# A change to a kernel

A Trainium2 kernel in raw Bass. Each change is traced through the code before it is run; then its result is given, and at the end why.

## The inputs

From the reference program:

~~~python
D_MODEL = 1024
BATCH = 1
SEQ = 1024
DEPTH = 1
DEC_BATCH = 1
DEC_SEQ = 64
PAST_LEN = 512
CHUNK = 64
Q_BLOCK = 128
H_FOX = 8
HD_FOX = 64
D_FOX = H_FOX * HD_FOX
D_CONV = 512
CONV_WIDTH = 31
CONV_STATE = CONV_WIDTH - 1
H_MEM = 4
HD_MEM = 128
D_MEM = H_MEM * HD_MEM
N_MEM = 256
N_BRANCH = 3
PEER_HEADS = 8
PEER_NKEYS = 128
PEER_N = PEER_NKEYS * PEER_NKEYS
PEER_DK = 256
PEER_TOPK = 16
PEER_TOK_BLOCK = 128
EPS = 1e-6
OFF_Q = 0
OFF_K = OFF_Q + D_FOX
OFF_V = OFF_K + D_FOX
OFF_F = OFF_V + D_FOX
OFF_GLU = OFF_F + H_FOX
OFF_MQ = OFF_GLU + 2 * D_CONV
OFF_G = OFF_MQ + D_MEM
IN_COLS = OFF_G + N_BRANCH * D_MODEL
kernel_name = 'fox_conformer_memory_peer_stream_step'
_drawn_inputs = setup_inputs
def setup_inputs(seed: int = 0) -> dict:
    key = jax.random.key(seed)
    ks = iter(jax.random.split(key, 40))
    def nrm(shape, scale):
        return jax.random.normal(next(ks), shape, jnp.float32) * scale
    def gain(shape):
        return 1.0 + nrm(shape, 0.05)
    L = DEPTH
    return {
        'x_prompt': nrm((BATCH, SEQ, D_MODEL), 1.0),
        'x_sample': nrm((DEC_BATCH, DEC_SEQ, D_MODEL), 1.0),
        'mem_prompt': nrm((BATCH, N_MEM, D_MODEL), 1.0),
        'cache_fox_k': nrm((L, DEC_BATCH, PAST_LEN, H_FOX, HD_FOX), 1.0),
        'cache_fox_v': nrm((L, DEC_BATCH, PAST_LEN, H_FOX, HD_FOX), 1.0),
        'cache_fox_logf': jax.nn.log_sigmoid(2.5 + nrm((L, DEC_BATCH, PAST_LEN, H_FOX), 0.5)),
        'cache_conv': nrm((L, DEC_BATCH, CONV_STATE, D_CONV), 0.5),
        'cache_mem_k': nrm((L, DEC_BATCH, N_MEM, H_MEM, HD_MEM), 1.0),
        'cache_mem_v': nrm((L, DEC_BATCH, N_MEM, H_MEM, HD_MEM), 1.0),
        'norm1_w': gain((L, D_MODEL)),
        'w_in': nrm((L, D_MODEL, IN_COLS), D_MODEL ** -0.5),
        'b_forget': 2.5 + nrm((L, H_FOX), 0.5),
        'fox_q_norm': gain((L, HD_FOX)),
        'fox_k_norm': gain((L, HD_FOX)),
        'w_fox_o': nrm((L, D_FOX, D_MODEL), D_FOX ** -0.5),
        'w_dw': nrm((L, CONV_WIDTH, D_CONV), CONV_WIDTH ** -0.5),
        'b_dw': nrm((L, D_CONV), 0.02),
        'conv_ln_w': gain((L, D_CONV)),
        'conv_ln_b': nrm((L, D_CONV), 0.02),
        'w_conv_o': nrm((L, D_CONV, D_MODEL), D_CONV ** -0.5),
        'mem_norm_w': gain((L, D_MODEL)),
        'w_mem_kv': nrm((L, D_MODEL, 2 * D_MEM), D_MODEL ** -0.5),
        'mem_q_norm': gain((L, HD_MEM)),
        'mem_k_norm': gain((L, HD_MEM)),
        'w_mem_o': nrm((L, D_MEM, D_MODEL), D_MEM ** -0.5),
        'w_out': nrm((L, D_MODEL, D_MODEL), D_MODEL ** -0.5),
        'norm2_w': gain((L, D_MODEL)),
        'peer_w_q': nrm((L, D_MODEL, PEER_HEADS * PEER_DK), D_MODEL ** -0.5),
        'peer_keys1': nrm((L, PEER_HEADS, PEER_NKEYS, PEER_DK // 2), (PEER_DK // 2) ** -0.5),
        'peer_keys2': nrm((L, PEER_HEADS, PEER_NKEYS, PEER_DK // 2), (PEER_DK // 2) ** -0.5),
        'peer_u': nrm((L, PEER_N, D_MODEL), D_MODEL ** -0.5),
        'peer_v': nrm((L, PEER_N, D_MODEL), 0.3),
    }
def setup_inputs(seed=0):
    import zlib
    import numpy as np
    out = dict(_drawn_inputs(seed))
    spreads = {}
    factors = {'cache_fox_logf': 21.532,
     'fox_q_norm': 4.113,
     'b_dw': 2.803,
     'conv_ln_b': 4.258,
     'mem_q_norm': 7.335}
    for name, (base, spread) in spreads.items():
        noise = np.random.default_rng([zlib.crc32(name.encode()), seed]).standard_normal(out[name].shape)
        drawn = base * np.exp(spread * noise) if base else spread * noise
        out[name] = __import__('jax').numpy.asarray(drawn.astype(out[name].dtype))
    for name, factor in factors.items():
        out[name] = (out[name] * factor).astype(out[name].dtype)
    return out
~~~

## The kernel

This version passes the check below. Parts that the changes do not touch are left out, as marked.

~~~python
from contextlib import ExitStack
import concourse.bass as bass
from concourse import mybir
F32 = mybir.dt.float32
F32R = mybir.dt.float32r
U32 = mybir.dt.uint32
ALU = mybir.AluOpType
ACT = mybir.ActivationFunctionType
AX = mybir.AxisListType.X
P = 128
D = 1024
KC = D // P
SEQ = 1024
NT = SEQ // P
SAM = 64
SAMPLE = NT
PAST = 512
TOK = SEQ + P
HF, DF = 8, 64
HM, DM = 4, 128
# ... lines 21 to 29 left out
C_GLU = 3 * HF * DF + HF
C_MQ = C_GLU + 2 * DC
C_G = C_MQ + HM * DM
GATES = 3 * D
S0 = 1
BANK = 512
# ... lines 36 to 50 left out
class Phase:
# ... lines 52 to 63 left out
    def sem(self, name, start=S0):
        sem = self.nc.alloc_semaphore(name=f"{self.tag}_{name}")
# ... lines 66 to 88 left out
NORMS = {"mk": DM, "q": DF, "k": DF, "mq": DM}
TURN_LAG = 2
Y_STORES = (("g3", 4), ("g4", 4), ("v", 5), ("g5", 6))
CACHED_RING = 3
# ... lines 93 to 110 left out
        before = groups[:i]
# ... lines 112 to 116 left out
def front(nc, io, scr, c, head_qT, head_kT):
    groups = front_groups()
    NB, XS, MEMS = 4, NT + 1 + NMEM // P, NMEM // P
    first = {name: next(g.i for g in groups if g.chunk == name) for name in IN_CHUNKS + ("f",)}
    last = {name: max(g.i for g in groups if g.chunk == name) for name in IN_CHUNKS + ("f",)}
    column = {"q": 0, "k": HF * DF, "v": 2 * HF * DF, "ga": C_GLU, "gb": C_GLU + DC, "mq": C_MQ}
    column.update({f"g{n}": C_G + n * BANK for n in range(GATES // BANK)})
    ROW_RING = 3
    with Phase(nc, "front") as p:
# ... lines 126 to 130 left out
        fw, fh, fl = p.sb("f_w", [P, KC, HF]), p.sb("f_upper", [P, KC, HF], F32R), p.sb("f_lower", [P, KC, HF], F32R)
# ... lines 132 to 145 left out
        bias = p.sb("forget_bias", [HF, 1])
        past = p.sb("past_logf", [P, PAST // P, HF])
        logf = p.sb("logf_rows", [P, NT + 1, HF])
# ... lines 149 to 151 left out
        logits, run = y[0:HF, 0, 0:SEQ + SAM], y[0:HF, 1, 0:SEQ + SAM]
        key_row = rows[0:HF].rearrange("p a n -> p (a n)")[:, 0:SEQ + SAM]
        junk = glu[:].rearrange("p a n -> p (a n)")
        ends = glu[0:HIST]
        zeros = junk[0:HF, 0:SEQ]
        past_T, suffix, ones = (kept[0:HF, k, :] for k in range(ROW_RING))
# ... lines 158 to 188 left out
        def turned_x(xi, part):
            if xi <= NT:
                return (xh if part == "upper" else xl)[:, :, xi * P:xi * P + TILE_ROWS[xi]]
            return (mh if part == "upper" else ml)[:, :, (xi - NT - 1) * P:(xi - NT) * P]
# ... lines 193 to 199 left out
        with nc.Block() as block:
            @block.sync
            def _(sp):
# ... lines 203 to 205 left out
                def load_w(ci):
# ... lines 207 to 209 left out
                    src = (io["w_mem_kv"][0, :, (name == "mv") * BANK:((name == "mv") + 1) * BANK] if name in ("mk", "mv")
                           else io["w_in"][0, :, column[name]:column[name] + BANK])
                    for k in range(KC):
                        sp.dma_start(raw[:, k, :], src[k * P:(k + 1) * P, :]).then_inc(s_raw[k], 16)
                def load_cached(i):
                    if i < PAST // P:
                        src = io["cache_fox_k"][0, 0, i * P:(i + 1) * P].rearrange("t h d -> t (h d)")
                    else:
                        src = io["cache_mem_k"][0, 0, (i - PAST // P) * P:(i - PAST // P + 1) * P].rearrange("t h d -> t (h d)")
                    sp.dma_start(cached[:, i % CACHED_RING, :], src).then_inc(s_cache[i % CACHED_RING], 16)
# ... lines 220 to 224 left out
                for name, src in (("mk", "mem_k_norm"), ("q", "fox_q_norm"), ("k", "fox_k_norm"), ("mq", "mem_q_norm")):
                    sp.dma_start(gains[name][:], io[src][0].partition_broadcast(P)).then_inc(s_gain, 16)
                sp.dma_start(past[:], io["cache_fox_logf"][0, 0].rearrange("(t p) h -> p t h", p=P)).then_inc(s_past, 16)
                sp.dma_start(bias[:], io["b_forget"][0].rearrange("(h o) -> h o", o=1)).then_inc(s_bias, 16)
                sp.dma_start(fw[:], io["w_in"][0, :, 3 * HF * DF:C_GLU].rearrange("(k p) n -> p k n", p=P)).then_inc(s_fw, 16)
# ... lines 230 to 232 left out
                def store(g):
                    if g.kind in ("copy", "gate"):
                        b = g.by_act % ROW_RING
                        sp.wait_ge(s_kept, S0 + g.kept + 1)
                        if g.chunk == "mv":
                            dst = mem_v[g.at]
                        elif g.chunk == "v":
                            dst = v_s if g.at == SAMPLE else v_p[g.at]
                        else:
                            n = int(g.chunk[1])
                            dst = scr["gates"][g.at, 0:g.rows, n * BANK:(n + 1) * BANK]
                        sp.dma_start(dst, kept[0:g.rows, b, :]).then_inc(s_kout[b], 16)
                    elif g.chunk in ("k", "mk"):
                        sp.wait_ge(s_norm, S0 + g.norm + 1)
                        dst = mem_k[g.at] if g.chunk == "mk" else k_s if g.at == SAMPLE else k_p[g.at]
                        sp.dma_start(dst, rows[0:g.rows, g.norm % ROW_RING, :]).then_inc(s_nout[g.norm % ROW_RING], 16)
                def store_turned(ti, dst, n, halves):
                    sp.wait_ge(s_turnk, S0 + ti + 1)
                    if halves:
                        for k in range(2):
                            sp.dma_start(dst[k::2].rearrange("h d t -> d h t"), stage[k * DF:(k + 1) * DF, ti % 2, :, 0:n]).then_inc(s_tout[ti % 2], 16)
                    else:
                        for k in range(2):
                            sp.dma_start(dst[2 * k:2 * k + 2].rearrange("h d t -> d h t"), stage[:, ti % 2, 2 * k:2 * k + 2, 0:n]).then_inc(s_tout[ti % 2], 16)
                def store_norm_turned(g):
                    t0 = g.at * P
                    if g.chunk == "mk":
                        dst = scr["mkT"][0, :, :, t0:t0 + P]
                    elif g.chunk == "mq":
                        dst = scr["mqT"][:, :, t0:t0 + g.rows]
                    elif g.chunk == "q":
                        dst = scr["qT"][:, 0:DF, t0:t0 + g.rows]
                    else:
                        at = SEQ + PAST if g.at == SAMPLE else t0
                        dst = scr["kT"][:, 0:DF, at:at + g.rows]
                    store_turned(turn_index[g.i], dst, g.rows, g.chunk in ("q", "k"))
# ... lines 269 to 357 left out
            def _(pe):
# ... lines 359 to 379 left out
                def group(g):
# ... lines 381 to 387 left out
                    for k in range(KC):
                        if g.i == first[g.chunk] and g.kind != "f":
                            pe.wait_ge(s_wl, S0 + KC * ci + k + 1)
                        for m, (xpart, part) in enumerate((("upper", "upper"), ("upper", "lower"), ("lower", "upper"))):
                            xs = xh if xpart == "upper" else xl
                            if g.kind in ("ga", "gb", "f"):
                                t0, n = SPANS[g.at]
                                w = (fh if part == "upper" else fl)[:, k, :] if g.kind == "f" else \
                                    (wh if part == "upper" else wl)[b][:, k, g.j * P:(g.j + 1) * P]
                                out = pC[0:HF if g.kind == "f" else P, bank, 0:n]
                                ins = pe.matmul(out, w, xs[:, k, t0:t0 + n], start=(k == 0 and m == 0), stop=(k == KC - 1 and m == 2))
                            else:
                                xi = NT + 1 + g.at if g.chunk in ("mk", "mv") else g.at
                                xs = turned_x(xi, xpart)
                                ins = pe.matmul(pC[0:g.rows, bank, :], xs[:, k, :], (wh if part == "upper" else wl)[b][:, k, :],
# ... lines 403 to 413 left out
                def turn_cached(i):
                    ti, src = MEMS + i, cached[:, i % CACHED_RING, :]
                    pe.wait_ge(s_cache[i % CACHED_RING], S0 + 16 * (i // CACHED_RING + 1))
                    pe.wait_ge(s_turnk, S0 + ti - 1)
                    for h in range(CT):
                        ins = pe.transpose(pT[:, turned_of(ti), h * P:(h + 1) * P], src[:, h * P:(h + 1) * P], c.ident[:])
# ... lines 420 to 427 left out
                for g in groups:
# ... lines 429 to 439 left out
                    if g.i == first["ga"]:
                        pe.wait_ge(s_past, S0 + 16)
                        for i in range(PAST // P):
                            ins = pe.transpose(pT[0:HF, 1, i * P:(i + 1) * P], past[:, i, :], c.ident[:])
                        ins.then_inc(s_pturn, 1)
                    if g.i == last["gb"]:
                        pe.wait_ge(s_logf, S0 + 1)
                        for t in range(NT + 1):
                            n = TILE_ROWS[t]
                            ins = pe.transpose(pT[0:n, 3, t * HF:(t + 1) * HF], logits[:, t * P:t * P + n], c.ident[0:HF, 0:HF])
# ... lines 450 to 461 left out
            def _(act):
# ... lines 463 to 469 left out
                def upper(xi):
# ... lines 471 to 473 left out
                    if xi + 2 < XS:
                        o = xi + 2
                        src = mem_x[o - NT - 1] if o > NT else x_p[o] if o < NT else io["x_sample"][0]
                        act.dma_start(x[o % 2][0:rows_of(o), :], src).then_inc(s_x[o % 2], 16)
                    for k in range(KC):
                        ins = act.activation(turned_x(xi, "upper")[:, k, :], pT[:, 2 * (xi % 2) + k // 4, k % 4 * P:k % 4 * P + n], ACT.Copy,
# ... lines 480 to 483 left out
                def take(g):
# ... lines 485 to 494 left out
                    elif g.kind in ("copy", "gate"):
# ... lines 496 to 500 left out
                        act.activation(kept[0:g.rows, r % ROW_RING, :], pC[0:g.rows, bank, :], ACT.Sigmoid if g.kind == "gate" else ACT.Copy)\
                           .then_inc(s_kept, 1)
                    elif g.kind == "ga":
                        t0, n = SPANS[g.at]
                        at = 2 * HIST + SEQ if g.at == 2 else HIST + t0
                        act.activation(aT[:, g.j, at:at + n], pC[:, bank, 0:n], ACT.Copy).then_inc(s_kept, 1)
# ... lines 507 to 518 left out
                def keep_turned(ti, n):
# ... lines 520 to 522 left out
                    act.activation(stage[:, ti % 2, :, 0:n], pT[:, turned_of(ti), :].rearrange("p (h t) -> p h t", t=P)[:, :, 0:n], ACT.Copy)\
# ... lines 524 to 542 left out
            def _(dve):
# ... lines 544 to 562 left out
                def take(g):
                    if g.kind == "norm":
                        m, bank, head = g.norm, g.i % NB, NORMS[g.chunk]
                        H = BANK // head
                        heads = lambda ap: ap.rearrange("p (h d) -> p h d", d=head)
# ... lines 568 to 579 left out
                        dve.tensor_tensor(heads(r), heads(pC[0:g.rows, bank, :]), sums[0:g.rows, m % 2, 0:H].unsqueeze(2).broadcast_to([g.rows, H, head]),
                                          ALU.mult).then_inc(s_scaled, 1)
                        dve.wait_ge(s_scaled, S0 + m + 1)
                        dve.tensor_tensor(heads(r), heads(r), gains[g.chunk][0:g.rows, :].unsqueeze(1).broadcast_to([g.rows, H, head]), ALU.mult)\
                           .then_inc(s_norm, 1)
                    elif g.kind == "f":
                        t0, n = SPANS[g.at]
                        dve.wait_ge(s_group, S0 + g.i + 1)
                        dve.tensor_scalar(logits[:, t0:t0 + n], pC[0:HF, g.i % NB, 0:n], bias[:, 0:1], None, ALU.add).then_inc(s_fgt, 1)
# ... lines 589 to 594 left out
                def past_keys():
# ... lines 596 to 599 left out
                    s.step(dve.memset(ones, 1.0))
                    s.link(dve.tensor_copy(past_T, pT[0:HF, 1, :][:, ::-1]))
                    s.link(dve.tensor_tensor_scan(suffix, past_T, zeros[:, 0:PAST], 0.0, ALU.add, ALU.add))
                    s.link(dve.tensor_tensor(suffix, suffix, past_T, ALU.subtract))
                    dve.tensor_copy(past_T, suffix[:, ::-1]).then_inc(s_pkey, 1)
                def decay():
                    dve.wait_ge(s_fgt, S0 + len(SPANS))
                    for r in range(MEMS):
                        dve.wait_ge(s_nout[r], S0 + 16)
                    dve.wait_ge(s_turn, S0 + MEMS)
                    s.link(dve.tensor_scalar(run, logits, -1.0, None, ALU.mult))
                    dve.tensor_tensor(run, run, logits, ALU.max).then_inc(s_abs, 1)
                    dve.wait_ge(s_log, S0 + 1)
                    dve.scalar_tensor_tensor(logits, logits, 0.0, run, ALU.min, ALU.subtract).then_inc(s_logf, 1)
                    dve.wait_ge(s_logf, S0 + 1)
                    s.step(dve.tensor_tensor_scan(run[:, 0:SEQ], logits[:, 0:SEQ], zeros, 0.0, ALU.add, ALU.add))
                    s.link(dve.tensor_tensor_scan(run[:, SEQ:], logits[:, SEQ:], zeros[:, 0:SAM], 0.0, ALU.add, ALU.add))
                    s.step(dve.tensor_scalar(key_row, run, -1.0, None, ALU.mult))
                    s.wait()
                    dve.sem_inc(s_krow, 1)
                def logf_rows():
                    dve.wait_ge(s_lturn, S0 + 1)
                    s.step(dve.tensor_copy(logf[:, 0:NT, :], pT[:, 3, 0:NT * HF].rearrange("p (t h) -> p t h", h=HF)))
                    s.wait()
                    dve.tensor_copy(logf[0:SAM, NT, :], pT[0:SAM, 3, NT * HF:(NT + 1) * HF]).then_inc(s_lrows, 1)
                def conv_ends():
                    dve.wait_ge(s_eturn, S0 + 1)
                    s.step(dve.tensor_copy(ends[:, 0, :], pT[0:HIST, 1, :]))
                    s.wait()
                    dve.tensor_copy(ends[:, 1, :], pT[0:HIST, 3, :]).then_inc(s_ends, 1)
                def conv():
                    t = Chain(dve, s_tap)
                    dve.wait_ge(s_a, S0 + len(SPANS) * CT)
                    dve.wait_ge(s_decout, S0 + 16 * 13)
                    for j in range(CT):
                        a, yj = aT[:, j, :], y[:, j % 2, :]
                        if j >= 2:
                            dve.wait_ge(s_yout[j % 2], S0 + 16 * (j // 2))
                        t.link(dve.tensor_scalar(yj, a[:, 0:CONV_OUT], taps[:, j, 0:1], c.vec[:, V_BDW + j:V_BDW + j + 1], ALU.mult, ALU.add))
                        for k in range(1, CW):
                            ins = dve.scalar_tensor_tensor(yj, a[:, k:k + CONV_OUT], taps[:, j, k:k + 1], yj, ALU.mult, ALU.add)
                            if k == CW - 1:
                                ins.then_inc(s_y, 1)
                            else:
                                t.link(ins)
                        if j == 0:
                            conv_ends()
                norm_x(0)
                norm_x(1)
                lower(0)
                lower(1)
                dve.wait_ge(s_cturn, S0 + 2)
                dve.tensor_copy(taps[:], pC[:, 2, 0:CT * CW].rearrange("p (j k) -> p j k", j=CT)).then_inc(s_const, 1)
                dve.tensor_copy(hist[:], pC[:, 3, 0:CT * HIST].rearrange("p (j k) -> p j k", j=CT)).then_inc(s_const, 1)
                for xi in range(2, XS):
                    lower(xi)
                dve.wait_ge(s_const, S0 + 4)
                dve.wait_ge(s_gain, S0 + 64)
                for name in ("q", "mq"):
                    s.step(dve.tensor_scalar(gains[name][:], gains[name][:], float(NORMS[name]) ** -0.5, None, ALU.mult))
                for g in groups[first["mk"]:first["g1"]]:
                    take(g)
                dve.wait_ge(s_group, S0 + last["mv"] + 1)
                s.step(dve.memset(aT[:, :, 0:HIST], 0.0))
                s.step(dve.tensor_copy(aT[:, :, HIST + SEQ:2 * HIST + SEQ], hist[:]))
                past_keys()
                dve.wait_ge(s_bias, S0 + 16)
                for g in groups[first["ga"]:first["gb"]]:
                    take(g)
                decay()
                for g in groups[first["gb"]:last["gb"] + 1]:
                    take(g)
                logf_rows()
                conv()
                s.wait()
                for g in groups[first["q"]:]:
# ... lines 676 to 684 stand in the diff
        self.fox = n < FOX_UNITS
        self.h = self.head if self.fox else self.head - HF
        self.b = self.head % 2
        self.rows = TILE_ROWS[self.tile]
        self.q_at = self.tile * P
        sample = self.tile == SAMPLE
        if self.fox:
            self.k_at, self.keys = (SEQ, PAST + SAM) if sample else (0, (self.tile + 1) * P)
            self.blocks = [(NT + j, P) for j in range(PAST // P)] + [(NT + PAST // P, SAM)] if sample else [(j, P) for j in range(self.tile + 1)]
        else:
            self.k_at, self.keys = NMEM * sample, NMEM
            self.blocks = [(NMEM // P * sample + j, P) for j in range(NMEM // P)]
        self.part = 2 if sample else self.tile // 4
        self.span = 3 * self.head + self.part
        self.col = 0 if sample else self.tile % 4 * P
        self.groups = [self.blocks[i:i + 4] for i in range(0, len(self.blocks), 4)]
        self.first, self.last = self.tile in (0, 4, SAMPLE), self.tile in (3, 7, SAMPLE)
class Span:
    def __init__(self, units):
        u = units[-1]
        self.n, self.fox, self.h, self.b, self.head, self.part = u.span, u.fox, u.h, u.b, u.head, u.part
        self.at, self.cols = units[0].q_at, sum(v.rows for v in units)
        self.blocks = [(vt, keys, units[j - 4 * self.part].col if self.fox and self.part < 2 and j > 4 * self.part else 0)
                       for j, (vt, keys) in enumerate(u.blocks)]
        self.groups = sum(len(v.groups) for v in units)
def attention_plan():
    units = [Unit(n) for n in range(UNITS)]
    step = -FOX_AHEAD
    for u in units:
        step = max(step, u.n - (FOX_AHEAD if u.fox else MEM_AHEAD))
        u.step, u.col_at = step, u.n % COLUMNS
        u.banks = [2 * (u.n % 2), 2 * (u.n % 2) + 1] if u.fox else [u.n % 4]
        u.slot, u.at = (u.n % PROBS, 0) if u.fox else (u.n // 2 % PROBS, u.n % 2 * BANK)
        before = units[:u.n]
        u.banks_after = max([o.n + 1 for o in before if set(o.banks) & set(u.banks)], default=0)
        u.probs_after = max([o.n + 1 for o in before if o.slot == u.slot and (o.fox or u.fox or o.at == u.at)], default=0)
    count = 0
    for u in units:
        u.group = [count + k for k in range(len(u.groups))]
        count += len(u.groups)
    spans = [Span([u for u in units if u.span == s]) for s in range(3 * (HF + HM))]
    for s in spans:
        s.until = max(u.group[-1] for u in units if u.span == s.n) + 1
    return units, spans
def blocks_at(n, spans):
    head, tile = n // (NT + 1), n % (NT + 1)
    now = []
    if 4 <= tile < SAMPLE and head < HF + HM:
        s = spans[3 * head]
        now.append((s, [b for b in range(len(s.blocks)) if b * 4 // len(s.blocks) == tile - 4]))
    for h, place in ((head, tile - SAMPLE), (head - 1, tile + 1)):
        if 0 <= h < HF + HM and 0 <= place < 4:
            s = spans[3 * h + 1]
            now.append((s, [b for b in range(len(s.blocks)) if b * 4 // len(s.blocks) == place]))
    if tile == 3 and head:
        s = spans[3 * head - 1]
        now.append((s, list(range(len(s.blocks)))))
    return now
class AttentionBuffers:
    def __init__(self, lent, first_head):
        def sb(name, shape, dt=F32):
            return lent.sb(f"attn_{name}", shape, dt)
        pairs = [(sb(f"q_T{b}", [P, SEQ + SAM]), sb(f"k_T{b}", [P, SEQ + PAST + SAM])) for b in range(2)]
        self.qT, self.kT = [first_head[0], pairs[1][0]], [first_head[1], pairs[1][1]]
        self.v = [sb(f"v{b}", [P, NT + PAST // P + 1, P]) for b in range(2)]
        self.probs = [sb(f"probs{k}", [P, 2 * BANK]) for k in range(PROBS)]
        self.pT = [sb(f"probs_T{k}", shape) for k, shape in enumerate(([P, NT // 2, BANK], [P, NT, BANK], [P, PAST // P + 1, SAM]))]
        self.top, self.total, self.inv = (sb(n, [P, COLUMNS]) for n in ("row_max", "row_sum", "row_scale"))
def attention(nc, io, scr, c, late):
    units, spans = attention_plan()
    n_past = PAST // P
    END = UNITS + 4
    with Phase(nc, "attn") as p:
        bufs, foxT, memT = late.attention, late.foxT, late.memT
        qT, kT, v, probs, pT = bufs.qT, bufs.kT, bufs.v, bufs.probs, bufs.pT
        top, total, inv = bufs.top, bufs.total, bufs.inv
        S, T, O = p.banks("scores", 4), p.banks("turned", 2), p.banks("out", 2)
        s_ones, s_masked = p.sem("ones"), p.sem("masked")
        s_in, s_v = p.sems("queries_and_keys_in_sbuf", 2), p.sems("values_in_sbuf", 2)
        s_scores, s_max, s_exp, s_inv, s_scaled = (p.sem(n) for n in ("scored", "max", "exp", "row_scale", "scaled"))
        s_turn, s_kept = p.sem("probs_turned"), p.sems("probs_T_kept", 2)
        s_mscaled, s_sums, s_o = p.sem("memory_scaled"), p.sem("summed"), p.sem("out_kept")
        def kept(count, engine):
            return (count + 1 - engine) // 2
        p.start()
        with nc.Block() as block:
            @block.sync
            def _(sp):
                v_p = io["fox_v_prompt"][0, 0].rearrange("(t p) h d -> h p t d", p=P)
                v_c = io["cache_fox_v"][0, 0].rearrange("(t p) h d -> h p t d", p=P)
                v_s = io["fox_v_sample"][0, 0].rearrange("t h d -> h t d")
                m_p = io["mem_v_prompt"][0, 0].rearrange("(t p) h d -> h p t d", p=P)
                m_c = io["cache_mem_v"][0, 0].rearrange("(t p) h d -> h p t d", p=P)
                def load(head):
                    b = head % 2
                    if head >= 2:
                        sp.wait_ge(s_scores, S0 + (NT + 1) * (head - 1))
                    if head == 0:
                        sp.sem_inc(s_in[b], 32)
                    elif head < HF:
                        sp.dma_start(qT[b][0:DF + 2, :], scr["qT"][head, :, 0:SEQ + SAM]).then_inc(s_in[b], 16)
                        sp.dma_start(kT[b][0:DF + 2, :], scr["kT"][head, :, 0:SEQ + PAST + SAM]).then_inc(s_in[b], 16)
                    else:
                        h = head - HF
                        sp.dma_start(qT[b][:], scr["mqT"][h, :, 0:SEQ + SAM]).then_inc(s_in[b], 16)
                        sp.dma_start(kT[b][:, 0:NMEM], scr["mkT"][0, h]).then_inc(s_in[b], 16)
                        sp.dma_start(kT[b][:, NMEM:2 * NMEM], scr["mkT"][1, h]).then_inc(s_in[b], 16)
                    if head >= 2:
                        sp.wait_ge(s_sums, S0 + 3 * (head - 1))
                    if head < HF:
                        sp.wait_ge(s_ones, S0 + 2)
                        cols = slice(b * DF, (b + 1) * DF)
                        sp.dma_start(v[b][:, 0:NT, cols], v_p[head]).then_inc(s_v[b], 16)
                        sp.dma_start(v[b][:, NT:NT + n_past, cols], v_c[head]).then_inc(s_v[b], 16)
                        sp.dma_start(v[b][0:SAM, NT + n_past, cols], v_s[head]).then_inc(s_v[b], 16)
                    else:
                        sp.dma_start(v[b][:, 0:NMEM // P, :], m_p[h]).then_inc(s_v[b], 16)
                        sp.dma_start(v[b][:, NMEM // P:2 * NMEM // P, :], m_c[h]).then_inc(s_v[b], 16)
                for head in range(HF + HM):
                    load(head)
                    if head == 1:
                        for w in late.w_branch.values():
                            w.load(sp)
            def rows_of(u):
                return probs[u.slot][0:u.rows, u.at:u.at + u.keys]
            def scores_of(u):
                return S[0:u.rows, u.banks[0]:u.banks[-1] + 1, :].rearrange("p a n -> p (a n)")[:, 0:u.keys]
            @block.gpsimd
            def _(pool):
                pool.memset(v[0][:, :, DF:], 1.0).then_inc(s_ones, 1)
                pool.memset(v[1][:, :, 0:DF], 1.0).then_inc(s_ones, 1)
                for u in units[FOX_UNITS:]:
                    k = u.col_at
                    pool.wait_ge(s_inv, S0 + u.n + 1)
                    pool.tensor_scalar(rows_of(u), rows_of(u), inv[0:u.rows, k:k + 1], None, ALU.mult).then_inc(s_mscaled, 1)
            @block.tensor
            def _(pe):
                def scores(u):
                    K = DF + 2 if u.fox else DM
                    loads = lambda head: 16 * sum(2 if o < HF else 3 for o in range(head % 2, head + 1, 2))
                    if u.tile == 0:
                        pe.wait_ge(s_in[u.b], S0 + loads(u.head))
                    pe.wait_ge(s_exp, S0 + u.banks_after)
                    for at in range(0, u.keys, BANK):
                        n = min(BANK, u.keys - at)
                        bank = u.banks[at // BANK]
                        ins = pe.matmul(S[0:u.rows, bank, 0:n], qT[u.b][0:K, u.q_at:u.q_at + u.rows], kT[u.b][0:K, u.k_at + at:u.k_at + at + n],
                                        start=True, stop=True)
                    ins.then_inc(s_scores, 1)
                def turn(u):
                    if u.fox:
                        pe.wait_ge(s_scaled, S0 + u.n + 1)
                    else:
                        pe.wait_ge(s_mscaled, S0 + u.n - FOX_UNITS + 1)
                    for g, blocks in zip(u.group, u.groups):
                        pe.wait_ge(s_kept[g % 2], S0 + g // 2)
                        for k, (vt, keys) in enumerate(blocks):
                            at = (vt - u.blocks[0][0]) * P
                            ins = pe.transpose(T[0:keys, g % 2, k * P:k * P + u.rows], probs[u.slot][0:u.rows, u.at + at:u.at + at + keys],
                                               c.ident[0:u.rows, 0:u.rows])
                        ins.then_inc(s_turn, 1)
                def sums(s, some):
                    if 0 in some:
# ... lines 848 to 853 stand in the diff
                        vt, keys, at = s.blocks[i]
                        ins = pe.matmul(O[:, s.n % 2, at:s.cols], v[s.b][0:keys, vt, :], pT[s.part][0:keys, i, at:s.cols],
                                        start=(i == 0), stop=(i == len(s.blocks) - 1), skip_group_check=True)
                        if i == len(s.blocks) - 1:
                            ins.then_inc(s_sums, 1)
                for n in range(-FOX_AHEAD, END):
                    if 0 <= n < UNITS:
                        turn(units[n])
                    for u in units:
                        if u.step == n:
                            scores(u)
                    for s, some in blocks_at(n, spans):
                        sums(s, some)
            def keep(eng, copy, u, e):
                for k, (g, blocks) in enumerate(zip(u.group, u.groups)):
                    if g % 2 == e:
                        keys = blocks[0][1]
                        eng.wait_ge(s_turn, S0 + g + 1)
                        eng.wait_ge(s_sums, S0 + max(0, u.span - 2))
                        copy(pT[u.part][0:keys, 4 * k:4 * k + len(blocks), u.col:u.col + u.rows],
                             T[0:keys, e, :].rearrange("p (k t) -> p k t", t=P)[:, 0:len(blocks), 0:u.rows]).then_inc(s_kept[e], 1)
            @block.scalar
            def _(act):
                def exps(u):
                    k = u.col_at
                    act.wait_ge(s_max, S0 + u.n + 1)
                    if u.probs_after:
                        act.wait_ge(s_turn, S0 + units[u.probs_after - 1].group[-1] + 1)
                    act.wait_ge(s_inv, S0 + max(0, u.n - COLUMNS + 1))
                    act.activation(rows_of(u), scores_of(u), ACT.Exp, bias=top[0:u.rows, k:k + 1],
                                   accum_out=total[0:u.rows, k:k + 1]).then_inc(s_exp, 1)
                def scaled(u):
                    k = u.col_at
# ... lines 887 to 897 stand in the diff
            @block.vector
            def _(dve):
                def maxes(u):
                    k = u.col_at
                    dve.wait_ge(s_scores, S0 + u.n + 1)
                    dve.wait_ge(s_exp, S0 + max(0, u.n - COLUMNS + 1))
                    if u.fox:
                        own = scores_of(u)[:, u.keys - u.rows:u.keys]
                        dve.tensor_tensor(own, own, c.causal[0:u.rows, 0:u.rows], ALU.add).then_inc(s_masked, 1)
                        dve.wait_ge(s_masked, S0 + u.n + 1)
                    dve.tensor_reduce(top[0:u.rows, k:k + 1], scores_of(u), AX, ALU.max, negate=True).then_inc(s_max, 1)
                def row_scale(u):
                    k = u.col_at
                    dve.wait_ge(s_exp, S0 + u.n + 1)
                    o = u.n - COLUMNS
                    if o >= FOX_UNITS:
                        dve.wait_ge(s_mscaled, S0 + o - FOX_UNITS + 1)
                    elif o >= 0:
                        dve.wait_ge(s_scaled, S0 + o + 1)
                    dve.reciprocal(inv[0:u.rows, k:k + 1], total[0:u.rows, k:k + 1]).then_inc(s_inv, 1)
                def out(s):
                    dve.wait_ge(s_sums, S0 + s.n + 1)
                    if s.fox:
                        mine = slice(s.b * DF, (s.b + 1) * DF)
                        dve.tensor_copy(foxT[mine, s.h // 2, s.at:s.at + s.cols], O[mine, s.n % 2, 0:s.cols]).then_inc(s_o, 1)
# ... lines 923 to 933 stand in the diff
                    for s, some in blocks_at(n, spans):
                        if len(s.blocks) - 1 in some:
                            out(s)
U_RING, V_RING = 8, 8
GROUP = 4
COLS = 32
DIAGS = 8
HEADS_AHEAD = 4
V_LAG, V_LAG_LAST = 12, 5
STEPS = NH * TOPK * NT + NH * TOPK // 2
HEADS = NH * (NT + 1)
ROUTE, SCORES_READ = 23, 6
def tile_of(n):
    return min(n // (NH * TOPK), SAMPLE)
def head_of(n):
    if n < NH * TOPK * NT:
        return n // TOPK, n % TOPK
    n -= NH * TOPK * NT
    return NH * NT + n // (TOPK // 2), n % (TOPK // 2)
def head_end(H):
    return TOPK * (H + 1) if H < NH * NT else NH * TOPK * NT + TOPK // 2 * (H - NH * NT + 1)
def tile_end(t):
    return head_end(NH * (t + 1) - 1)
class Weights:
    def __init__(self, phase, name, source):
        self.source, self.pieces = source, source.shape[0] // P
        self.buf = phase.sb(name, [P, self.pieces, source.shape[1]])
        self.ready = phase.sem(f"{name}_in_sbuf")
    def load(self, sp):
        for k in range(self.pieces):
            sp.dma_start(self.buf[:, k, :], self.source[k * P:(k + 1) * P, :]).then_inc(self.ready, 16)
    def wait(self, eng):
        eng.wait_ge(self.ready, S0 + 16 * self.pieces)
class Late:
    def __init__(self, nc, io, p, first_head):
        self.p = p
        sb = p.sb
        self.h2, self.h2T, self.x2 = sb("h2", [P, D]), sb("h2_T", [P, KC, P]), [sb("x2_0", [P, D])]
        self.keysT = sb("keys_T", [P, 2 * NH, NK])
        self.stats, self.mv, self.std, self.rstd = sb("ln_stats", [P, 6]), sb("ln_mean_var", [P, 2]), sb("ln_std", [P, 1]), sb("ln_scale", [P, 1])
        self.ss, self.root, self.inv = sb("x2_sum", [P, 1]), sb("x2_root", [P, 1]), sb("x2_scale", [P, 1])
        self.idx, self.g = sb("expert_idx", [P, HEADS_AHEAD, TOPK], U32), sb("expert_gate", [P, HEADS_AHEAD, TOPK])
        self.twins = sb("twin_identity", [P, SAM])
        self.twin_idx, self.twin_g = sb("twin_idx", [P, HEADS_AHEAD, TOPK // 2], U32), sb("twin_gate", [P, HEADS_AHEAD, TOPK // 2])
        self.dots, self.gl, self.wt = (sb(n, [P, COLS]) for n in ("dots", "gelu", "weights"))
        self.qs, self.qT = sb("q", [P, 2 * NK]), sb("q_T", [P, 2, P])
        self.top, self.topi, self.topf = sb("side_top", [P, 2, TOPK]), sb("side_idx", [P, 2, TOPK], U32), sb("side_idx_f", [P, 2, TOPK])
        self.hot = sb("one_hot", [P, 2 * TOPK * TOPK])
        self.best, self.pos = sb("best", [P, TOPK]), sb("best_pos", [P, TOPK], U32)
        self.split, self.splitf = sb("pos_split", [P, 2, TOPK], U32), sb("pos_split_f", [P, 2, TOPK])
        self.pick, self.iota = sb("picked", [P, 2 * TOPK]), sb("iota", [P, TOPK])
        self.ebias, self.ex, self.esum, self.einv = sb("exp_bias", [P, 1]), sb("exps", [P, TOPK]), sb("exp_sum", [P, 1]), sb("exp_scale", [P, 1])
        with Lent(nc, None) as lent:
            self.foxT, self.memT = lent.sb("fox_T", [P, DC // P, SEQ + SAM]), lent.sb("mem_T", [P, HM, SEQ + SAM])
            lent.sem = p.sem
            self.w_branch = {n: Weights(lent, f"w_{n}_o", io[f"w_{n}_o"][0]) for n in ("fox", "mem", "conv")}
        self.u = [sb(f"u_rows{k}", [P, D]) for k in range(U_RING)]
        self.v = [sb(f"v_rows{k}", [P, D]) for k in range(V_RING)]
        self.x2.append(sb("x2_1", [P, D]))
        self.mT, self.gain = sb("merged_T", [P, KC, P]), sb("norm2_gain", [P, D])
        self.diag = [sb(f"diag{k}", [P, P]) for k in range(DIAGS)]
        self.tile_sum = sb("tile_sum", [P, D])
        with Lent(nc, "right") as lent:
            self.attention = AttentionBuffers(lent, first_head)
        p.side = "right"
        half = NH // 2 * 2 * NK
        self.w_out = Weights(p, "w_out", io["w_out"][0])
        self.w_q = [Weights(p, "w_q_low", io["peer_w_q"][0][:, 0:half])]
        with Lent(nc, "right") as lent:
            self.y, self.m = ([lent.sb(f"{n}{b}", shape) for b in range(2)] for n, shape in (("merge_y", [P, CT, P]), ("merged", [P, D])))
            self.gates = [lent.sb(f"gates{k}", [P, D]) for k in range(2)]
            self.yn, self.convT = lent.sb("y_normed", [P, DC]), lent.sb("conv_T", [P, CT, P])
            self.mT0, self.gain0 = lent.sb("merged_T_0", [P, KC, P]), lent.sb("norm2_gain_0", [P, D])
        self.w_q.append(Weights(p, "w_q_high", io["peer_w_q"][0][:, half:2 * half]))
def merge_and_experts(nc, io, scr, c, L, p):
# ... lines 1009 to 1040 left out
    with nc.Block() as block:
        @block.sync
        def _(sp):
            def load_y(t):
                n, at = TILE_ROWS[t], SEQ + HIST if t == SAMPLE else t * P
                sp.wait_ge(s_yturn, S0 + max(0, t - 1))
                sp.dma_start(y[t % 2][:, :, 0:n], scr["y"].rearrange("j p t -> p j t")[:, :, at:at + n]).then_inc(s_yin[t % 2], 16)
            def load_gates(r):
                t, br = r // 3, r % 3
                if t <= SAMPLE:
# ... lines 1051 to 1053 left out
            def load_x(t):
                halves = [io["x_sample"][0]] * 2 if t == SAMPLE else [x_p[t, 0:SAM, :], x_p[t, SAM:P, :]]
# ... lines 1056 to 1058 left out
            for s, (name, dst) in enumerate((("peer_keys1", h2), ("peer_keys2", x2[0]))):
                sp.dma_start(dst[:].rearrange("p (h d) -> p h d", h=NH), io[name][0].rearrange("h k d -> k h d")).then_inc(s_keys, 16)
# ... lines 1061 to 1068 left out
            for t in range(NT + 1):
# ... lines 1070 to 1072 left out
                if t + 2 <= SAMPLE:
# ... lines 1074 to 1077 left out
                if t == SAMPLE:
# ... lines 1079 to 1098 left out
            sp.dma_start(io["y_sample"][0], x2[SAMPLE % 2][0:SAM, :]).then_inc(s_yout, 16)
# ... lines 1100 to 1129 left out
        def _(pe):
            for h in range(NH):
# ... lines 1132 to 1135 left out
                for s, src in enumerate((h2, x2[0])):
                    ins = pe.transpose(pH[:, h % 2, s * P:(s + 1) * P], src[:, h * P:(h + 1) * P], c.ident[:])
# ... lines 1138 to 1164 left out
            def turn_merged(t):
# ... lines 1166 to 1171 left out
                src = h2 if t else m[0]
                for k in range(KC):
                    ins = pe.transpose(pH[:, k // 4, (k % 4) * P:(k % 4 + 1) * P], src[:, k * P:(k + 1) * P], c.ident[:])
# ... lines 1175 to 1216 left out
            for t in range(NT + 1):
                for br in range(3):
# ... lines 1219 to 1221 left out
                    if br == 2 and t < SAMPLE:
# ... lines 1223 to 1251 left out
            for n in range(STEPS):
                t, (H, j) = tile_of(n), head_of(n)
                at = n - (tile_end(t - 1) if t else 0)
                if t == SAMPLE:
# ... lines 1256 to 1283 left out
                if t < SAMPLE:
# ... lines 1285 to 1294 left out
                rows = SAM if t == SAMPLE else P
# ... lines 1296 to 1302 left out
        def _(act):
            for h in range(NH):
                act.wait_ge(s_kturn, S0 + h + 1)
                act.activation(keysT[:, 2 * h:2 * h + 2, :], pH[:, h % 2, 0:2 * P].rearrange("p (s k) -> p s k", s=2), ACT.Copy)\
# ... lines 1307 to 1321 left out
            def keep_merged(t):
                act.wait_ge(s_mturn, S0 + t + 1)
                act.activation((mT if t else L.mT0)[:], pH[:].rearrange("p a (k t) -> p (a k) t", t=P), ACT.Copy).then_inc(s_mT, 1)
# ... lines 1325 to 1330 left out
            def keep_h2(t):
                act.wait_ge(s_hturn, S0 + t + 1)
                act.wait_ge(s_q, S0 + NH * t)
                act.activation(h2T[:], pH[:].rearrange("p a (k t) -> p (a k) t", t=P), ACT.Copy).then_inc(s_hT, 1)
            def keep_query(R):
                act.wait_ge(s_q, S0 + R + 1)
                act.wait_ge(s_qt, S0 + R)
                act.activation(qs[:], pQ[:, 0, 0:2 * NK], ACT.Copy).then_inc(s_qk, 1)
            def keep_turned(R):
                act.wait_ge(s_qt, S0 + R + 1)
                act.wait_ge(s_sc, S0 + R)
                act.activation(qT[:], pQ[:, 0, 2 * P:4 * P].rearrange("p (s t) -> p s t", s=2), ACT.Copy).then_inc(s_qtk, 1)
# ... lines 1343 to 1346 left out
            def diagonals(G):
                act.wait_ge(s_wt, S0 + G + 1)
                for n in range(GROUP * G, GROUP * (G + 1)):
                    if n >= DIAGS:
                        act.wait_ge(s_sum, S0 + n - DIAGS + 1)
                    rows = SAM if tile_of(n) == SAMPLE else P
                    act.activation(diag[n % DIAGS][:, 0:rows], twins[:] if rows == SAM else c.ident[:], ACT.Copy,
# ... lines 1354 to 1358 left out
            def keep_sum(t):
                act.wait_ge(s_sum, S0 + tile_end(t))
                act.wait_ge(s_y, S0 + t)
                act.activation(tile_sum[:], acc[:].rearrange("p a n -> p (a n)"), ACT.Copy).then_inc(s_tile, 1)
            root_y(0)
            for t in range(NT + 1):
# ... lines 1365 to 1375 left out
                if t < SAMPLE:
# ... lines 1377 to 1387 left out
            for G in range(STEPS // GROUP):
# ... lines 1389 to 1396 left out
                if t < SAMPLE:
# ... lines 1398 to 1424 left out
        def _(dve):
# ... lines 1426 to 1497 left out
            def halves(dst, src, done):
                half = TOPK // 2
                dve.tensor_copy(dst[0:SAM], src[0:SAM, 0:half]).then_inc(done, 1)
                dve.tensor_copy(dst[SAM:P], src[SAM:P, half:]).then_inc(done, 1)
# ... lines 1502 to 1530 left out
            def total(t):
                rows = SAM if t == SAMPLE else P
                if t == SAMPLE:
# ... lines 1534 to 1536 left out
                rows_sum = acc[0:rows, :, :].rearrange("p a n -> p (a n)") if t == SAMPLE else tile_sum[:]
# ... lines 1538 to 1566 left out
            def gated(t, br):
# ... lines 1568 to 1574 left out
                for h in range(2):
                    cols = slice(h * BANK, (h + 1) * BANK)
                    gate_of, dst = gates[r % 2][0:n, cols], m[t % 2][0:n, cols]
                    dve.wait_ge(s_prod, S0 + 2 * r + h + 1)
                    dve.tensor_tensor(gate_of if br else dst, pP[0:n, h, :], gate_of, ALU.mult).then_inc(s_used, 1)
                    dve.wait_ge(s_used, S0 + 2 * r + h + 1)
                    if br:
                        sums.link(dve.tensor_tensor(dst, dst, gate_of, ALU.add))
# ... lines 1583 to 1594 left out
            for t in range(NT + 1):
                for br in range(3):
                    gated(t, br)
                if t < SAMPLE:
# ... lines 1599 to 1602 left out
            for n in range(STEPS):
# ... lines 1604 to 1610 left out
                if t < SAMPLE:
# ... lines 1612 to 1627 left out
            total(SAMPLE)
OUTS = (("y_prompt", (1, SEQ, D)), ("y_sample", (1, SAM, D)),
        ("fox_k_prompt", (1, 1, SEQ, HF, DF)), ("fox_v_prompt", (1, 1, SEQ, HF, DF)), ("fox_logf_prompt", (1, 1, SEQ, HF)),
        ("conv_prompt", (1, 1, HIST, DC)),
        ("mem_k_prompt", (1, 1, NMEM, HM, DM)), ("mem_v_prompt", (1, 1, NMEM, HM, DM)),
        ("fox_k_sample", (1, 1, SAM, HF, DF)), ("fox_v_sample", (1, 1, SAM, HF, DF)), ("fox_logf_sample", (1, 1, SAM, HF)),
# ... lines 1634 to 1636 left out
def build(nc, io):
    scr = {name: nc.dram_tensor(f"scr_{name}", shape, F32).ap() for name, shape in (
        ("qT", (HF, DF + 2, TOK)), ("kT", (HF, DF + 2, PAST + TOK)),
        ("mqT", (HM, DM, TOK)), ("mkT", (2, HM, DM, NMEM)), ("gates", (NT + 1, P, GATES)),
# ... lines 1641 to 1658 left out
def kernel(**inputs):
# ... lines 1660 to 1665 left out
    for name in INS:
        a = _np.ascontiguousarray(inputs[name])
        arrays[f"in_{name}"] = a
        io[name] = nc.dram_tensor(f"in_{name}", a.shape, _mybir.dt.from_np(a.dtype), kind="ExternalInput").ap()
    for name, shape in OUTS:
        io[name] = nc.dram_tensor(f"out_{name}", shape, F32, kind="ExternalOutput").ap()
# ... lines 1672 to 1674 left out
~~~

## The check

Each version is built for the chip and then run in the instruction-level simulator with its race detector on. The run must end, and the outputs must be finite and agree with the reference within bounds. A version can fail by a data race, a semaphore race, a deadlock, NaN or inf, wrong values, a read of memory that it has not written, or a refusal by the build. The simulator fills memory that was never written with NaN and refuses most reads of bytes that still belong to an earlier tile. The race detector takes semaphore waits and drains, with what follows from them, as order. Queue order serves between TensorE's matmuls and transposes, except in the row-tile case below; on another engine it does not order a compute instruction's write after an earlier compute instruction's read, whatever the distance. It also counts as data races, when nothing orders them, two engines on one PSUM bank and 32-partition quadrant, reads included; two matmuls from different row tiles of one tiling mode into one bank and quadrant; and two Pool instructions in which different Q7 cores both read or both write the same 16 partitions, the cores being counted from each operand's start partition. A wait on an engine's compute instruction covers its earlier compute instructions. Most reads of SBUF or PSUM bytes last written under another tensor's name are refused, padding included.

## Change 1, to the kernel above

~~~diff
--- before.py
+++ after.py
@@ -676,9 +676,9 @@
                     take(g)
 FOX_UNITS, MEM_UNITS = HF * (NT + 1), HM * (NT + 1)
 UNITS = FOX_UNITS + MEM_UNITS
-PROBS = 3
+PROBS = 4
 COLUMNS = 8
-FOX_AHEAD, MEM_AHEAD = 2, 4
+FOX_AHEAD, MEM_AHEAD = 3, 4
 class Unit:
     def __init__(self, n):
         self.n, self.head, self.tile = n, n // (NT + 1), n % (NT + 1)
@@ -848,6 +848,8 @@
                         for e in range(2):
                             pe.wait_ge(s_kept[e], S0 + kept(s.until, e))
                         pe.wait_ge(s_o, S0 + max(0, s.n - 1))
+                        if s.part == 0 and s.head < 2:
+                            pe.wait_ge(s_ones, S0 + s.head + 1)
                         if s.part == 0:
                             pe.wait_ge(s_v[s.b], S0 + 16 * sum(3 if o < HF else 2 for o in range(s.b, s.head + 1, 2)))
                     for i in some:
@@ -887,11 +889,11 @@
                     act.wait_ge(s_inv, S0 + u.n + 1)
                     act.activation(rows_of(u), rows_of(u), ACT.Copy, scale=inv[0:u.rows, k:k + 1]).then_inc(s_scaled, 1)
                 for n in range(-FOX_AHEAD, UNITS):
-                    if n >= 0:
-                        keep(act, lambda dst, src: act.activation(dst, src, ACT.Copy), units[n], 0)
                     for u in units[:FOX_UNITS]:
                         if u.step + 1 == n:
                             scaled(u)
+                    if n >= 0:
+                        keep(act, lambda dst, src: act.activation(dst, src, ACT.Copy), units[n], 0)
                     for u in units:
                         if u.step == n:
                             exps(u)
@@ -923,11 +925,11 @@
                     else:
                         dve.tensor_copy(memT[:, s.h, s.at:s.at + s.cols], O[:, s.n % 2, 0:s.cols]).then_inc(s_o, 1)
                 for n in range(-FOX_AHEAD, END):
-                    if 0 <= n < UNITS:
-                        keep(dve, lambda dst, src: dve.tensor_copy(dst, src), units[n], 1)
                     for u in units:
                         if u.step + 1 == n:
                             row_scale(u)
+                    if 0 <= n < UNITS:
+                        keep(dve, lambda dst, src: dve.tensor_copy(dst, src), units[n], 1)
                     for u in units:
                         if u.step == n:
                             maxes(u)
~~~

### Trace

1. The hunks in order.
 - `PROBS` 3→4: one more `probs3` tile, new slots `u.n % PROBS`. `FOX_AHEAD` 2→3: `u.step`, and all loop starts.
 - `sums` gains `pe.wait_ge(s_ones, S0 + s.head + 1)` for part 0 of heads 0 and 1.
 - ACT: `scaled` moves ahead of `keep(..., 0)`.
 - DVE: `row_scale` moves ahead of `keep(..., 1)`.

2. Space. `probs3` is `[P, 2 * BANK]` fp32, 4096 bytes per partition, inside `Lent(nc, "right")`. Attention's right side: q/k pairs 2×(4352+6400)=21504, v 2×6656=13312, probs 16384, pT 8192+16384+1280=25856, columns 96; total 77152 bytes. The same side later holds `w_out` 32768, `w_q_low` 32768, and then 32768 for either the merge buffers or `w_q_high`: 98304. If `Lent` returns its space as its use suggests, the right-hand peak is not attention. `Lent` itself is left out, as is the placement of `first_head`.

3. Steps. Fox unit n has step n−3: unit 0 at −3, unit 71 at 68. Unit 72 has max(68, 68)=68, so step 68 carries units 71 and 72; 73 is at 69, 107 at 103. `END`=112 covers `row_scale(107)` at 104.

4. Does the reordered cycle deadlock? For a middle fox step n:
 - PE: `turn(n)`, `scores(n+3)`, sums.
 - ACT: `scaled(n+2)`, `keep(n)`, `exps(n+3)`.
 - DVE: `row_scale(n+2)`, `keep(n)`, `maxes(n+3)`, outs.
 `turn(n)` needs `scaled(n)`, from ACT step n−2. `scores(n+3)` needs exp n+1, also ACT step n−2. `row_scale(n+2)` needs exp n+2 from ACT step n−1; `scaled(n+2)` needs that row scale, which is first in DVE's step n. `maxes(n+3)` needs PE step n. Every edge points to an earlier step or to an earlier place in the same step, so no cycle forms here.

5. First trips. At −3, −2, −1 PE issues scores 0, 1, 2. `scores(2)` reuses banks 0–1 with `banks_after`=1, exp 0, issued by ACT at −3. `scaled(0)` runs at −2, after `row_scale(0)` on DVE at −2. `turn(0)` at 0 finds it issued.

6. Are the four slots protected? `exps(4)` at step 1 writes slot 0, `probs_after`=1, so it waits for unit 0's last transpose group, PE step 0. Generally `exps(n)` at n−3 waits for `turn(n-4)`.

7. The fox-to-memory seam. Unit 72 uses bank 0, last used by 70: exp 70 is at ACT step 67, before 68. Unit 73 uses bank 1, also after 70; unit 74 uses bank 2, after exp 71 at ACT 68. Slots: 72 and 73 have slot 0 and wait for `turn(68)`, which precedes scores 71 on PE at step 68. 74/75 wait for `turn(69)`, 76/77 for 70, 78/79 for 71; 80 returns to slot 0 and waits for `turn(72)`. Each turn precedes its exponential's step. Pool's in-place scaling completes through `s_mscaled` before `turn`, so a slot overwrite after `s_turn` also follows Pool.

8. Column reuse with `COLUMNS`=8. `top` is rewritten after exp n−8, `total` after `s_inv` n−8, `inv` after the scale of n−8 (`s_scaled` or `s_mscaled`). The lead is at most four, so these are old events and remain explicit waits.

9. Loads against the larger lead. `scores(9h)` runs at step 9h−3 for fox heads. SP reaches head h's q/k loads after the `s_sums` wait of head h−1, value `S0 + 3*(h-2)`; that last span is summed at head h−1 tile 3, step 9h−6. The overwritten pair is guarded by `s_scores` for head h−2. For h=3: sums at 12, unit 17's scores at 14, needed at 24. For memory, h=8: 66 against 68; h=11: 93 against 95. The margin shrinks without reversing.

10. Moved keeps. `keep` still waits on `s_turn` and `s_sums`; `turn` still waits on `s_kept` before reusing T's bank. Could moving a keep starve `sums`? Span part 1 starts at tile 8 and needs tile 7's keep, one step earlier on ACT and DVE; neither blocks there by step 4. The O banks' `s_o` waits are untouched.

11. New `s_ones` wait. Pool issues both memsets first, with no waits; values reach S0+1 and S0+2 in FIFO order. Head 0 waits for the first, head 1 for both. SP's `wait_ge(s_ones, S0 + 2)` before the value loads already implied it, so the line adds neither a hang nor an ambiguous increment.

12. Weighing. The riskiest new access is `exps` writing a reused or shared slot at the seam, closed by the `s_turn` wait computed from `probs_after`. The lead, bank and load margins all hold. The remaining doubt is unprinted allocation. The forecast is a pass.

Verdict before the run: it passes the check (chance of passing: 90 in 100).

### Result

The version failed with a data race.

~~~text
RaceCondition: Single-core race (core 0)
READ(attn_v1) without proper synchronization with prior op WRITE(attn_v1) which is Pool instruction #237, but this READ is only synchronized with Pool instructions through #235.
Prior Instruction I-6162 :  PL Memset out=[dt.float32@attn_v1_set:[[1664, 128], [128, 13], [1, 64]]] mode=Const constant=1065353216  update:S[attn_ones]++1
Current Instruction I-6240 :  PE Matmult out=[dt.float32@attn_out_ps_set+512:[[1024, 128], [1, 512]]] in=[dt.float32@attn_probs_T0_set+512:[[2048, 128], [1, 512]], dt.float32@attn_v1_set+128:[[1664, 128], [1, 128]]] start_tensor_calc=False stop_tensor_calc=True tile_size=(128, 128) tile_position=(0, 0)  update:S[attn_summed]++1
~~~

## Trying a fix

The matmul reads `v[1]` block 1 and `probs_T0` block 1 into O bank 1, 512 columns wide, with stop set. A fox block 1 in part 0 is only 384 wide and is not the last, so this is a two-block memory span. Its number I-6240 lies soon after the memset I-6162, at the start of PE's work. `FOX_AHEAD` = 3 starts the loops at n = -3. There `blocks_at` computes head -1 and tile 6; `head < HF + HM` admits -1, and `spans[3 * head]` wraps to span 33, head 11. For two blocks, `b * 4 // 2 == 2` selects block 1. As 0 is not in `some`, no wait runs, `s_ones` included. The old start, n = -2, gave tile 7 and no block. `blocks_at` must reject negative heads; mending it there serves both PE and DVE. The tile 3 clause has the same slip, because -1 is truthy.

~~~diff
--- before.py
+++ after.py
@@ -730,5 +730,5 @@
     head, tile = n // (NT + 1), n % (NT + 1)
     now = []
-    if 4 <= tile < SAMPLE and head < HF + HM:
+    if 4 <= tile < SAMPLE and 0 <= head < HF + HM:
         s = spans[3 * head]
         now.append((s, [b for b in range(len(s.blocks)) if b * 4 // len(s.blocks) == tile - 4]))
@@ -737,5 +737,5 @@
             s = spans[3 * h + 1]
             now.append((s, [b for b in range(len(s.blocks)) if b * 4 // len(s.blocks) == place]))
-    if tile == 3 and head:
+    if tile == 3 and head > 0:
         s = spans[3 * head - 1]
         now.append((s, list(range(len(s.blocks)))))
~~~

At n = -3 every clause now rejects head -1, so PE issues no early sum, and DVE drops the matching early `out`, which would have waited for 34 sums and hung. Results for n from 0 on are unchanged, including span 35 at n = 111. The patch adds no count and no space. The longer lead, four slots and moved keeps have not yet run to the end, so a fault hidden by this early stop is the main risk; the recounted waits show none. Chance of passing: 91 in 100.

The patched version passed the check.

The run confirms that with negative heads rejected the version passes, so no second fault in it stops the check; the patched version was not run on a chip. The patch cures the fault and gives up no overlap and no part of the change. The `head > 0` hunk has no effect at this lead, since tile 3 of head -1 needs n = -6, and no run tested it alone. Calling `blocks_at` only from n = 0, on PE and DVE, would serve too.

## Why change 1 failed

A bound on one side of an index is no bound once Python's floor division and wrapping list indices meet a negative step. `4 <= tile < SAMPLE and head < HF + HM` did not keep negative heads out. Before the change, at step -2, only the quotient test did, and by chance: tile 7 asks for quotient 3, while blocks 0 and 1 give 0 and 2.

By the code a chip would be harmed too (not run): `out` at -3 makes DVE wait for `S0 + 34` on `s_sums`, while `turn(0)` needs `row_scale(0)`, later on that blocked DVE. Only the stray increment arrives: a hang.

The trace in hindsight. Step 5 is where the fault was missed, at a sentence true but incomplete: "At −3, −2, −1 PE issues scores 0, 1, 2." It ran `scores` at the new first step but not `blocks_at`, assuming that nothing is summed before step 0. Its closing claim, that `turn(0)` finds `scaled(0)` issued, is false by the code: DVE waits in `out` at -3, so `row_scale(0)` at -2 is never reached. No step evaluated -3 // 9 = -1 and -3 % 9 = 6; the printed guard had no lower bound, which shows the call before any run.

Step 4's list of "sums" and "outs" covered only a middle step, so it missed the DVE wait in `out`. Steps 10 and 11 looked at the `s_o` and `s_ones` waits without noting that they stand under `if 0 in some`, and step 10's "neither blocks there" rests on that middle step and fails in this version, where DVE stops at -3. The patched version, with the stray call gone, ran to the end.

Step 9's formula is also false. The wait met through `load(h-1)` is `3*(h-2)`, completed at step 9(h-2)+3 = 9h-15, not 9h-6. For h=8 the later guard is unit 62's scores at 59, against 68; for h=11 unit 89's at 85, against 95. These two margins were wider than stated; the figures for h=3 (12, 14, 24) are right.

Step 7's "Each turn precedes its exponential's step" is not exact for unit 72, whose exponential shares step 68 with `turn(68)`. No harm follows, since PE issues that turn before the scores of unit 72.

To carry over. When a change starts a software-pipelined loop at a more negative index, evaluate every helper called at the new index, with Python's floor division, modulo and negative list indices. Check too whether waits under a first-block test are skipped there.
